# A change to a kernel

A Trainium2 kernel in raw Bass. Each change is traced through the code before it is run; then its result is given, and at the end why.

## The inputs

From the reference program:

~~~python
D_MODEL = 1024
BATCH = 1
SEQ = 1024
DEPTH = 1
N_META = 16
CHUNK = 128
Q_BLOCK = 128
PAD = CHUNK - N_META
D_SSD = 2 * D_MODEL
SSD_HEAD_DIM = 64
H_SSD = D_SSD // SSD_HEAD_DIM
SSD_GROUPS = 4
D_STATE = 128
CONV_K = 4
CONV_DIM = D_SSD + 2 * SSD_GROUPS * D_STATE
H_ATT = 16
ATT_HEAD_DIM = 64
D_ATT = H_ATT * ATT_HEAD_DIM
N_COLS = D_SSD + CONV_DIM + H_SSD + D_ATT + 3 * D_ATT + H_ATT + 2 * D_MODEL
EPS = 1e-6
PLE_DIM = 256
HEAD_DIM = 64
DIFF_HEADS = 4
DIFF_QK = 2 * HEAD_DIM
DIFF_V = 2 * HEAD_DIM
DIFF_WIDTH = DIFF_HEADS * DIFF_V
DIL_HEADS = 8
DIL_WIDTH = DIL_HEADS * HEAD_DIM
DIL_PATTERNS = ((128, 1), (512, 4), (2048, 16))
MIX_WIDTH = DIFF_WIDTH + DIL_WIDTH
NORM_EPS = 1e-6
MASK_VALUE = -1e30
IN_SPLIT_SIZES = (
    DIFF_HEADS * DIFF_QK,
    DIFF_HEADS * DIFF_QK,
    DIFF_WIDTH,
    DIL_WIDTH,
    DIL_WIDTH,
    DIL_WIDTH,
    MIX_WIDTH,
)
IN_WIDTH = sum(IN_SPLIT_SIZES)
_drawn_inputs = setup_inputs
def setup_inputs(seed=0):
    out = dict(first_inputs(seed))
    for name, value in second_inputs(seed + 1).items():
        if name != "x":
            out[name + "_2"] = value
    return out
def setup_inputs(seed=0):
    import zlib
    import numpy as np
    out = dict(_drawn_inputs(seed))
    spreads = {}
    factors = {'mix_norm_g_2': 6.635,
     'diff_q_norm_g_2': 8.0,
     'diff_k_norm_g_2': 8.0,
     'lambda_q1_2': 6.07,
     'lambda_k1_2': 4.399,
     'lambda_k2_2': 3.909,
     'diff_sub_norm_g_2': 8.0,
     'dil_q_norm_g_2': 8.0,
     'dil_k_norm_g_2': 8.0,
     'ple_norm_g_2': 8.0}
    for name, (base, spread) in spreads.items():
        noise = np.random.default_rng([zlib.crc32(name.encode()), seed]).standard_normal(out[name].shape)
        drawn = base * np.exp(spread * noise) if base else spread * noise
        out[name] = __import__('jax').numpy.asarray(drawn.astype(out[name].dtype))
    for name, factor in factors.items():
        out[name] = (out[name] * factor).astype(out[name].dtype)
    return out
~~~

## The kernel

This version passes the check below. Parts that the changes do not touch are left out, as marked.

~~~python
import concourse.bass as bass
from concourse import mybir
from contextlib import ExitStack
import math
F32 = mybir.dt.float32
F32R = mybir.dt.float32r
BF16 = mybir.dt.bfloat16
ALU = mybir.AluOpType
ACT = mybir.ActivationFunctionType
P = 128
D = 1024
T = 1024
META = 16
L = META + T
KT = D // P
CH = T // P
# ... lines 17 to 27 left out
def semaphore(nc, ctx, name):
    USED.append(ctx.enter_context(nc.semaphore(name)))
    return USED[-1]
# ... lines 31 to 40 left out
    def __init__(self, eng, sem, per=0, i=0):
        self.eng, self.sem, self.per, self.i, self.n = eng, sem, per, i, 0
# ... lines 43 to 50 left out
def gemm_k(nc, out, w_hi, w_lo, a_hi, a_lo, k, kk=KT):
    nc.tensor.matmul(out, w_hi[:, k], a_hi, start=(k == 0), stop=False)
    nc.tensor.matmul(out, w_hi[:, k], a_lo, start=False, stop=False)
    return nc.tensor.matmul(out, w_lo[:, k], a_hi, start=False, stop=(k == kk - 1))
def gemm(nc, out, w_hi, w_lo, a_hi, a_lo, kk=KT, first=True, final=True):
    for k in range(kk):
        nc.tensor.matmul(out, w_hi[:, k], a_hi(k), start=(k == 0 and first), stop=False)
        nc.tensor.matmul(out, w_hi[:, k], a_lo(k), start=False, stop=False)
        last = nc.tensor.matmul(out, w_lo[:, k], a_hi(k), start=False, stop=(k == kk - 1 and final))
    return last
# ... lines 61 to 63 left out
class Weights:
    def __init__(self, nc, ctx, name, raw_slots=4):
        self.nc, self.R = nc, raw_slots
        self.raw = ctx.enter_context(nc.sbuf_tensor(name + "_raw", [P, raw_slots, KT, P], F32))
        self.hi = ctx.enter_context(nc.sbuf_tensor(name + "_hi", [P, 2, KT, P], F32R))
        self.lo = ctx.enter_context(nc.sbuf_tensor(name + "_lo", [P, 2, KT, P], F32R))
# ... lines 70 to 75 left out
        self.used = s("_used")
# ... lines 77 to 80 left out
    def load(self, eng, i, per, n, src):
        eng.wait_ge(self.raw_free, i * per + n + 1)
        eng.dma_start(self.raw[:, n % self.R].rearrange("p k n -> p (k n)"), src).then_inc(self.loaded[n % self.R], 16)
# ... lines 84 to 94 left out
    def wait(self, eng, i, per, n):
        eng.wait_ge(self.ready, i * per + n + 1)
def norm_phase(nc, K, name, xT, cols, pieces, gain, u_hi, u_lo):
    C = cols
    with ExitStack() as ctx:
        sq = ctx.enter_context(nc.sbuf_tensor(name + "_sq", [P, 2, C], F32))
        rs = ctx.enter_context(nc.sbuf_tensor(name + "_rs", [P, C], F32))
# ... lines 102 to 104 left out
        squared, summed, rooted, inverted = s("_squared"), s("_summed"), s("_rooted"), s("_inverted")
        scaled, hi_ok, lo_ok = s("_scaled"), s("_hi"), s("_lo")
        block = ctx.enter_context(nc.Block())
        ps = K.psum
# ... lines 109 to 151 left out
        turned, copied = s("x_turned"), s("x_copied")
        ms = s("eps_set")
        block = ctx.enter_context(nc.Block())
        ps = K.psum
# ... lines 156 to 202 left out
        sb = lambda n, sh, dt=F32: ctx.enter_context(nc.sbuf_tensor(n, sh, dt))
# ... lines 204 to 217 left out
        w_in, w_split, proj, V, A, G, X, pemm, st = (s("dtf_" + n) for n in
            ["loaded", "wsplit", "projected", "dve", "act", "pool", "x", "pe", "stored"])
        block = ctx.enter_context(nc.Block())
        ps = K.psum
# ... lines 222 to 317 left out
                nc.vector.tensor_copy(sm[:, g, 2], B["sp"][:, :, h])
# ... lines 319 to 323 left out
        sb = lambda n, sh, dt=F32: ctx.enter_context(nc.sbuf_tensor(n, sh, dt))
        W = Weights(nc, ctx, "ws", 2)
# ... lines 326 to 336 left out
        par = sb("conv_par", [P, GROUPS, 38])
        s = lambda n: semaphore(nc, ctx, "s1_" + n)
        par_in, small_ok = s("par_in"), s("small_ok")
        proj_ok, raw_ok, conv_ok, silu_ok = s("proj"), s("raw"), s("conv"), s("silu")
# ... lines 341 to 344 left out
        h_ok, t_ok, y_ok, y1_ok = s("h"), s("t"), s("y"), s("y1")
        b_ok, exp_ok, xst_ok = s("btok"), s("exp"), s("xst")
        u_ok, sq_ok, norm_sum, rooted, yf_ok, stored = s("u"), s("sq"), s("normsum"), s("rooted"), s("yf"), s("stored")
        dchain = s("dve_chain")
        block = ctx.enter_context(nc.Block())
        ps = K.psum
        bank = lambda n, w=512: ps[:, 512 * n:512 * n + w]
        w_src = K.d["w_ssd"].rearrange("(g n) p k -> g n p k", g=GROUPS)
        y_dst = K.s["y"].rearrange("(g f) p t -> g f p t", g=GROUPS)
# ... lines 354 to 600 left out
        sb = lambda n, sh, dt=F32: ctx.enter_context(nc.sbuf_tensor(n, sh, dt))
        W = Weights(nc, ctx, "wo1", 4)
# ... lines 603 to 607 left out
        hi_ok, lo_ok, done, copied, stored = s("hi"), s("lo"), s("done"), s("copied"), [s("stored0"), s("stored1")]
        block = ctx.enter_context(nc.Block())
        ps = K.psum
# ... lines 611 to 668 left out
def run_passes(eng, n, one):
    with eng.Fori(0, n // 2 - 1) as i:
        one(i * 2, 0, True)
        one(i * 2 + 1, 1, True)
    one(n - 2, 0, True)
    one(n - 1, 1, False)
def fox_phase(nc, K, u_hi, u_lo):
    PAIRS = ATT_H // 2
    NB = 16
    step = [(b // 8, b % 8) for b in range(NB)]
    keys = lambda i: META + P * (i + 1)
    groups = [(b, k0, min(4, step[b][1] + 2 - k0)) for b in range(NB) for k0 in range(0, step[b][1] + 2, 4)]
    NG = len(groups)
    last_of = [max(x for x in range(NG) if groups[x][0] == b) for b in range(NB)]
    by_act = [x % 2 == 1 for x in range(NG)]
    n_act, n_dve = sum(by_act), NG - sum(by_act)
    units = [(0, a, b) for a, b in HALVES] + [(1, a, b) for a, b in THIRDS] + [(2, a, b) for a, b in THIRDS] + \
            [(3, a, b) for a, b in HALVES]
    NU, USES, PER = len(units), len(units) + 3, len(units) + 5
    items = [(u, k) for u in range(NU) for k in range(KT)] + [(NU + m, 0) for m in range(3)]
    share = lambda x: items[len(items) * x // NG:len(items) * (x + 1) // NG]
    with ExitStack() as ctx:
        sb = lambda n, sh, dt=F32: ctx.enter_context(nc.sbuf_tensor(n, sh, dt))
        W = Weights(nc, ctx, "wf", 2)
        qT, kT, vT, zT = sb("f_qT", [P, 2, T]), sb("f_kT", [P, 2, L]), sb("f_vT", [P, L]), sb("f_zT", [P, 2, T])
        vtok = sb("f_v", [P, 2, CH + 1, P])
        ncb = sb("f_decay", [P, 2, 2, L])
        S = sb("f_scores", [P, 3, L])
        pt = sb("f_pT", [P, 2, 4, P])
        otok = sb("f_o", [P, CH, P])
        yt = sb("f_y", [P, T])
        mx, nm, ls, rl = (sb(n, [P, 2, NB]) for n in ("f_max", "f_negmax", "f_sum", "f_rsum"))
        s = lambda n: semaphore(nc, ctx, "f_" + n)
        nc_in = [s("decay_in0"), s("decay_in1")]
        mm6, free6, carried = s("bank6_full"), s("bank6_free"), s("carried")
        qk_ok, ttr_ok, neg_ok, exp_ok = s("qk"), s("biased"), s("negmax"), s("exp")
        turned, copy_dve, copy_act, pv_ok = s("turned"), s("copy_dve"), s("copy_act"), s("pv")
        rl_ok, o_ok, z_ok, stored = s("rl"), s("o"), s("z"), s("stored")
        block = ctx.enter_context(nc.Block())
        ps = K.psum
        sbase = lambda i: 0 if i % 2 else 1536
        TB, FB, OB = 2560, 3072, 3584
        w_src = K.d["w_fox"].rearrange("(g n) p k -> g n p k", n=8)
        nc_src = K.s["nc"].rearrange("(g j) l -> g j l", j=4)
        def wait_copy(eng, p, x):
            if by_act[x]:
                eng.wait_ge(copy_act, p * n_act + x // 2 + 1)
            else:
                eng.wait_ge(copy_dve, p * n_dve + x // 2 + 1)
# ... lines 718 to 767 left out
            def turn(p, x):
                b, k0, n = groups[x]
                if k0 == 0:
                    pe.wait_ge(exp_ok, p * NB + b + 1)
                if x >= 1:
                    wait_copy(pe, p, x - 1)
                for m in range(n):
                    c = 0 if k0 + m == 0 else META + P * (k0 + m - 1)
                    last = nc.tensor.transpose(ps[:, TB + P * m:TB + P * (m + 1)], S[:, b % 3, c:c + P], K.ident[:, :])
                last.then_inc(turned, 1)
            def values(p, r, x):
                b, k0, n = groups[x]
                j, i = step[b]
                if k0 == 0:
                    pe.wait_ge(o_ok, p * NB + b + 1)
                wait_copy(pe, p, x)
                for m in range(n):
                    kb = k0 + m
                    rows, c = (META, CH) if kb == 0 else (P, kb - 1)
                    last = nc.tensor.matmul(ps[:, OB:OB + 64], pt[0:rows, x % 2, m], vtok[0:rows, r, c, 64 * j:64 * j + 64],
                                            start=(kb == 0), stop=(kb == i + 1))
                last.then_inc(pv_ok, 1)
# ... lines 790 to 817 left out
        def _(act):
# ... lines 819 to 832 left out
            def exps(p, r, b):
                n = keys(step[b][1])
                act.wait_ge(neg_ok, p * NB + b + 1)
                nc.scalar.activation(S[:, b % 3, 0:n], S[:, b % 3, 0:n], ACT.Exp, bias=nm[:, r, b:b + 1],
                                     accum_out=ls[:, r, b:b + 1]).then_inc(exp_ok, 1)
            def one(p, r, more):
# ... lines 839 to 857 left out
            def y_dst(p):
# ... lines 859 to 867 left out
        def _(dve):
# ... lines 869 to 872 left out
            def biased(p, r, b):
                j, i = step[b]
                n = keys(i)
                if b == 0:
                    dve.wait_ge(nc_in[r], p * 16 + 32 - 16 * r)
                dve.wait_ge(qk_ok, p * NB + b + 1)
                dve.wait_ge(turned, p * NG + last_of[b - 3] + 1 - (NG if b < 3 else 0) + NG)
                dve.sem_inc(carried, 1)
                nc.vector.tensor_tensor_reduce(out=S[:, b % 3, 0:n], in0=ps[:, sbase(i):sbase(i) + n], in1=ncb[:, r, j, 0:n],
                                               scale=0.125, scalar=-3e38, op0=ALU.add, op1=ALU.max,
                                               accum_out=mx[:, r, b:b + 1]).then_inc(ttr_ok, 1)
                dve.wait_ge(ttr_ok, p * NB + 2 * NB + b + 1)
                nc.vector.tensor_scalar(nm[:, r, b:b + 1], mx[:, r, b:b + 1], -1.0, None, ALU.mult).then_inc(neg_ok, 1)
            def one(p, r, more):
# ... lines 887 to 907 left out
            def output(p, r, b):
                j, i = step[b]
                dve.wait_ge(exp_ok, p * NB + b + 1)
                nc.vector.reciprocal(rl[:, r, b:b + 1], ls[:, r, b:b + 1]).then_inc(rl_ok, 1)
                dve.wait_ge(rl_ok, p * NB + b + 1)
                dve.wait_ge(pv_ok, p * NG + last_of[b] + 1)
                nc.vector.tensor_scalar(otok[:, i, 64 * j:64 * j + 64], ps[:, OB:OB + 64], rl[:, r, b:b + 1], None,
                                        ALU.mult).then_inc(o_ok, 1)
# ... lines 916 to 918 left out
def merge_phase(nc, K, u_hi, u_lo):
    with ExitStack() as ctx:
        sb = lambda n, sh, dt=F32: ctx.enter_context(nc.sbuf_tensor(n, sh, dt))
        W = Weights(nc, ctx, "wm", 3)
# ... lines 923 to 926 left out
        bias = sb("m_bias", [P, 2 * KT])
# ... lines 928 to 930 left out
        stored = [s("stored0"), s("stored1")]
        block = ctx.enter_context(nc.Block())
        ps = K.psum
        w_src = K.d["w_merge"].rearrange("(g n) p k -> g n p k", n=6)
        def store(act, f):
            act.wait_ge(m_ok, f + 1)
            act.dma_start(K.s["merged"][f], pssd[:, f % 2]).then_inc(stored[f % 2], 16)
            if f + 2 < KT:
                act.wait_ge(stored[f % 2], 16 * (f // 2 + 1))
                act.dma_start(pssd[:, f % 2], K.s["pssd"][f + 2]).then_inc(p_in[f % 2], 16)
# ... lines 941 to 1026 left out
def linear_phase(nc, K, name, src, w_src, dst, raw_slots=4):
    with ExitStack() as ctx:
        sb = lambda n, sh, dt=F32: ctx.enter_context(nc.sbuf_tensor(name + n, sh, dt))
        W = Weights(nc, ctx, name + "w", raw_slots)
# ... lines 1031 to 1035 left out
        ps = K.psum
# ... lines 1037 to 1066 left out
        def _(act):
# ... lines 1068 to 1070 left out
            for u in range(2 * KT):
                act.wait_ge(unit, u + 1)
                nc.scalar.activation(dst[:, u // 2, 512 * (u % 2):512 * (u % 2 + 1)], ps[:, 512 * (u % 8):512 * (u % 8 + 1)],
                                     ACT.Copy).then_inc(copied, 1)
# ... lines 1075 to 1079 left out
def residual_phase(nc, K, o, gain, xr):
    with ExitStack() as ctx:
        sb = lambda n, sh, dt=F32: ctx.enter_context(nc.sbuf_tensor(n, sh, dt))
        sq, rs = sb("r_sq", [P, 2, T]), sb("r_rs", [P, T])
        s = lambda n: semaphore(nc, ctx, "r_" + n)
        x_in, squared, summed, rooted, inv, scaled, added = (s(n) for n in ["xin", "squared", "summed", "rooted", "inv", "scaled", "added"])
        block = ctx.enter_context(nc.Block())
        ps = K.psum
# ... lines 1088 to 1091 left out
        def _(act):
            for k in range(KT):
                if k >= 2:
                    act.wait_ge(summed, k - 1)
                nc.scalar.activation(sq[:, k % 2], o[:, k], ACT.Square).then_inc(squared, 1)
            act.wait_ge(summed, KT)
            for h in range(2):
                nc.scalar.activation(rs[:, 512 * h:512 * (h + 1)], ps[:, 512 * h:512 * (h + 1)], ACT.Sqrt, scale=1.0 / D,
                                     bias=K.eps[:, 0:1]).then_inc(rooted, 1)
        @block.tensor
        def _(pe):
            for k in range(KT):
                pe.wait_ge(squared, k + 1)
                for h in range(2):
                    last = nc.tensor.matmul(ps[:, 512 * h:512 * (h + 1)], K.ones[:, :], sq[:, k % 2, 512 * h:512 * (h + 1)],
                                            start=(k == 0), stop=(k == KT - 1))
                last.then_inc(summed, 1)
        @block.vector
        def _(dve):
            dve.wait_ge(rooted, 2)
            nc.vector.reciprocal(rs[:, :], rs[:, :]).then_inc(inv, 1)
            dve.wait_ge(inv, 1)
            for k in range(KT):
                nc.vector.scalar_tensor_tensor(o[:, k], o[:, k], gain[:, k:k + 1], rs[:, :], ALU.mult, ALU.mult).then_inc(scaled, 1)
            dve.wait_ge(x_in, 16)
            for k in range(KT):
                dve.wait_ge(scaled, k + 1)
                nc.vector.tensor_tensor(xr[:, k], xr[:, k], o[:, k], ALU.add).then_inc(added, 1)
def mixer_phase(nc, K, name, dil, u_hi, u_lo):
    NPASS, NB, NI = 4, 16, 8
# ... lines 1122 to 1160 stand in the diff
            sp.dma_start(dist[:, :], K.d["dist"]).then_inc(par_in, 16)
            if dil:
# ... lines 1163 to 1171 stand in the diff
                for n in range(4):
                    W.split(pool, h, 4, n)
# ... lines 1174 to 1380 stand in the diff
        sb = lambda n, sh: ctx.enter_context(nc.sbuf_tensor("lam_" + n, sh, F32))
        v, pr, e, par = sb("v", [P, 4, 64]), sb("pr", [P, 2, 64]), sb("e", [P, 2]), sb("par", [P, 3])
        s = lambda n: semaphore(nc, ctx, "lam_" + n)
        v_in, V, A = s("in"), s("dve"), s("act")
        block = ctx.enter_context(nc.Block())
        @block.sync
        def _(sp):
            sp.dma_start(v[:, :, :].rearrange("p a b -> p (a b)"), K.d["lambdas"].to_broadcast([P, 256])).then_inc(v_in, 16)
            sp.dma_start(par[:, :], K.d["par_diff"]).then_inc(v_in, 16)
        @block.scalar
        def _(act):
            act.wait_ge(V, 2)
            nc.scalar.activation(e[:, :], e[:, :], ACT.Exp).then_inc(A, 1)
        @block.vector
        def _(dve):
            ch = Chain(dve, V)
            dve.wait_ge(v_in, 32)
            vv = v[:, :, :].rearrange("p (a b) n -> p a b n", b=2)
# ... lines 1399 to 1401 left out
            ch.link(nc.vector.tensor_tensor(K.neglam[:, :], e[:, 1:2], e[:, 0:1], ALU.subtract))
            ch.link(nc.vector.tensor_scalar(K.neglam[:, :], K.neglam[:, :], -LAM0, None, ALU.add))
            ch.link(nc.vector.tensor_scalar(K.outgain[:, :], par[:, 2:3], 1.0 - LAM0, None, ALU.mult))
def add_phase(nc, K, xr, o):
    with ExitStack() as ctx:
        added = semaphore(nc, ctx, "added2")
        block = ctx.enter_context(nc.Block())
        @block.vector
        def _(dve):
            for k in range(KT):
                nc.vector.tensor_tensor(xr[:, k], xr[:, k], o[:, k], ALU.add).then_inc(added, 1)
def final_phase(nc, K, u_hi, u_lo, xr):
    with ExitStack() as ctx:
        sb = lambda n, sh, dt=F32: ctx.enter_context(nc.sbuf_tensor("g_" + n, sh, dt))
        W = Weights(nc, ctx, "gw", 4)
        p_in = sb("p", [P, CH, 2 * P])
        pT, p_hi, p_lo = sb("pT", [P, 2, T]), sb("p_hi", [P, 2, T], F32R), sb("p_lo", [P, 2, T], F32R)
        pw, pw_hi, pw_lo = sb("pw", [P, KT, 2 * P]), sb("pw_hi", [P, KT, 2, P], F32R), sb("pw_lo", [P, KT, 2, P], F32R)
        gate = sb("gate", [P, T])
        ot = sb("out", [P, 2, CH, P])
        s = lambda n: semaphore(nc, ctx, "g_" + n)
        in_p, in_w, pturn, p_ok, p_hi_ok, p_lo_ok, w_hi_ok, w_lo_ok = (s(n) for n in
            ["in_p", "in_w", "pturn", "p_ok", "p_hi", "p_lo", "w_hi", "w_lo"])
        gate_mm, ple_mm, sig_ok, prod_ok, sum_ok, turned, copied = (s(n) for n in
            ["gate_mm", "ple_mm", "sig", "prod", "sum", "turned", "copied"])
        stored = [s("stored0"), s("stored1")]
        block = ctx.enter_context(nc.Block())
        ps = K.psum
# ... lines 1430 to 1462 left out
        def _(pe):
# ... lines 1464 to 1472 left out
            def turn(f):
                pe.wait_ge(sum_ok, f + 1)
                for h in range(2):
                    if f >= 1:
                        pe.wait_ge(copied, 2 * f + h - 1)
                    for m in range(4):
                        last = nc.tensor.transpose(ps[:, 2048 + 512 * h + P * m:2048 + 512 * h + P * (m + 1)],
                                                   xr[:, f, 512 * h + P * m:512 * h + P * (m + 1)], K.ident[:, :])
                    last.then_inc(turned, 1)
# ... lines 1482 to 1529 left out
def program(nc, d, s):
    K = Kernel(d, s)
    with ExitStack() as top:
        sb = lambda n, sh, dt=F32: top.enter_context(nc.sbuf_tensor(n, sh, dt))
        K.psum = top.enter_context(nc.psum_tensor("psum", [P, 4096], F32))
        K.ident, K.tri, K.ones = sb("ident", [P, P]), sb("tri", [P, P]), sb("ones", [P, P])
        K.identb, K.maskb = sb("identb", [P, P], BF16), sb("maskb", [P, P], BF16)
        K.eps = sb("eps", [P, 1])
        K.mask = sb("mask", [P, P])
        K.pairs = sb("pairs", [P, P])
        K.neglam, K.outgain = sb("neglam", [P, 1]), sb("outgain", [P, 1])
        K.gains = sb("gains", [P, 4 * KT])
        with ExitStack() as one:
            sb1 = lambda n, sh, dt=F32: one.enter_context(nc.sbuf_tensor(n, sh, dt))
            u_hi, u_lo = sb1("u_hi", [P, KT, L], F32R), sb1("u_lo", [P, KT, L], F32R)
# ... lines 1545 to 1597 left out
def kernel(**inputs):
# ... lines 1599 to 1602 left out
    I = {k: np.asarray(v) for k, v in inputs.items()}
    g = lambda n: I[n][0]
    A = {}
# ... lines 1606 to 1640 left out
    dist = np.abs(np.arange(P)[:, None] + (T - P) - np.arange(2 * T - P)[None, :])
# ... lines 1642 to 1650 left out
    for n, a in A.items():
        a = np.ascontiguousarray(a)
        arrays["in_" + n] = a
        ins[n] = (nc.dram_tensor("in_" + n, a.shape, mb.dt.from_np(a.dtype), kind="ExternalInput").ap())
    ins["out"] = nc.dram_tensor("out_0", (1, T, D), F32, kind="ExternalOutput").ap()
# ... lines 1656 to 1664 left out
~~~

## The check

Each version is built for the chip and then run in the instruction-level simulator with its race detector on. The run must end, and the outputs must be finite and agree with the reference within bounds. A version can fail by a data race, a semaphore race, a deadlock, NaN or inf, wrong values, a read of memory that it has not written, or a refusal by the build. The simulator fills memory that was never written with NaN and refuses most reads of bytes that still belong to an earlier tile. The race detector takes semaphore waits and drains, with what follows from them, as order. Queue order serves between TensorE's matmuls and transposes, except in the row-tile case below; on another engine it does not order a compute instruction's write after an earlier compute instruction's read, whatever the distance. It also counts as data races, when nothing orders them, two engines on one PSUM bank and 32-partition quadrant, reads included; two matmuls from different row tiles of one tiling mode into one bank and quadrant; and two Pool instructions in which different Q7 cores both read or both write the same 16 partitions, the cores being counted from each operand's start partition. A wait on an engine's compute instruction covers its earlier compute instructions. Most reads of SBUF or PSUM bytes last written under another tensor's name are refused, padding included.

## Change 1, to the kernel above

~~~diff
--- before.py
+++ after.py
@@ -1122,39 +1122,57 @@
     step = [(b // 8, b % 8) for b in range(NB)] if dil else [(b % 2, b // 2) for b in range(NB)]
     LEN = 2 * T - P
     NT = NB if dil else NI
+    SPR = NB // NT
+    NS = 3 if dil else 4
     VW = 64 if dil else P
+    NG = 2 * NT
+    by_act = [x % 2 == 1 or not dil for x in range(NG)]
+    n_act, n_dve = sum(by_act), NG - sum(by_act)
+    units = [(t, 512 * h, 512 * (h + 1)) for t in range(4) for h in range(2)]
+    NU, USES, PER = len(units), len(units) + 2, len(units) + 4
+    SUMS = 10
+    items = []
+    for u in range(NU):
+        items += [(u, k) for k in range(4)] + ([(SUMS + u - 1, 0)] if 1 <= u <= 4 else []) + [(u, k) for k in range(4, KT)]
+    items += [(NU, 0), (NU + 1, 0)]
+    TAIL = 9
+    body, tail = items[:-TAIL], items[-TAIL:]
+    share = lambda x: body[len(body) * x // NG:len(body) * (x + 1) // NG]
     with ExitStack() as ctx:
         sb = lambda n, sh, dt=F32: ctx.enter_context(nc.sbuf_tensor(name + n, sh, dt))
         W = Weights(nc, ctx, name + "w", 2)
-        qk, vT, zT = sb("_qk", [P, 2, T]), sb("_vT", [P, T]), sb("_zT", [P, T])
-        vtok = sb("_v", [P, CH, P])
+        qk = sb("_qk", [P, 2, 2, T])
+        vT, zT = sb("_vT", [P, T]), sb("_zT", [P, 2, T])
+        vtok = sb("_v", [P, 2, CH, P])
         dist = sb("_dist", [P, LEN])
         count = sb("_count", [P, LEN]) if dil else None
-        bias = sb("_bias", [P, 2 if dil else 1, LEN])
-        slopes = sb("_slopes", [P, 8])
-        par = sb("_par", [P, 3])
-        S = sb("_scores", [P, 4, T])
-        sq, rs = S[:, 0:2], S[:, 2:4]
+        bias = sb("_bias", [P, LEN])
+        slopes, par = sb("_slopes", [P, 8]), sb("_par", [P, 3])
+        S = sb("_scores", [P, NS, T])
+        sq = sb("_sq", [P, 2, 512])
         pt = sb("_pT", [P, 2, 4, P])
         otok = sb("_o", [P, CH, P])
         osq = sb("_osq", [P, P])
-        yt = vT
-        mx, nm, ls, rl = (sb(n, [P, NB]) for n in ("_max", "_negmax", "_sum", "_rsum"))
-        oss, ors = sb("_oss", [P, NI]), sb("_ors", [P, NI])
-        s = lambda n: semaphore(nc, ctx, name + n)
-        par_in, proj, proj_ok, squared, summed, rooted, inv, qk_ready = (s("_" + n) for n in
-            ["par", "proj", "proj_ok", "squared", "summed", "rooted", "inv", "qk_ready"])
-        vturn, v_ok, bias_ok, qk_ok, ttr_ok, neg_ok, exp_ok, carried = (s("_" + n) for n in
-            ["vturn", "v_ok", "bias_ok", "qk_ok", "ttr", "neg", "exp", "carried"])
-        turned, pt0, pt1, pv_ok, rl_ok, part_ok, w_ok, o_ok, ss_ok, or_ok, on_ok, oturn, y_ok, stored = (s("_" + n) for n in
-            ["turned", "pt0", "pt1", "pv", "rl", "part", "w", "o", "ss", "or", "on", "oturn", "y", "stored"])
+        mx, nm, ls, rl = (sb(n, [P, 2, NB]) for n in ("_max", "_negmax", "_sum", "_rsum"))
+        oss = sb("_oss", [P, NI])
+        s = lambda n: semaphore(nc, ctx, name + "_" + n)
+        par_in, mm6, free6, squared, summed, logged, rooted, normed = (s(n) for n in
+            ["par", "bank6_full", "bank6_free", "squared", "summed", "logged", "rooted", "normed"])
+        bias_ok, qk_ok, ttr_ok, neg_ok, exp_ok, carried = (s(n) for n in ["bias", "qk", "biased", "negmax", "exp", "carried"])
+        turned, copy_act, copy_dve, pv_ok, rl_ok, part_ok, w_ok, o_ok, ss_ok, on_ok, z_ok = (s(n) for n in
+            ["turned", "copy_act", "copy_dve", "pv", "rl", "part", "w", "o", "ss", "on", "z"])
+        stored = [s("stored0"), s("stored1")]
         block = ctx.enter_context(nc.Block())
         ps = K.psum
+        TB, SB, FB, OB = 2048, 2560, 3072, 3584
         w_src = (K.d["w_dil"] if dil else K.d["w_diff"]).rearrange("(g n) p k -> g n p k", g=NPASS)
         tile0 = 4 if dil else 0
-        y_dst = K.s["mix"]
-        units = [(t, 512 * h, 512 * (h + 1)) for t in range(4) for h in range(2)]
         n_par = 4 if dil else 3
+        def wait_copy(eng, p, x):
+            if by_act[x]:
+                eng.wait_ge(copy_act, p * n_act + sum(by_act[:x]) + 1)
+            else:
+                eng.wait_ge(copy_dve, p * n_dve + x - sum(by_act[:x]) + 1)
         @block.sync
         def _(sp):
             W.credits_raw(sp)
@@ -1163,9 +1181,18 @@
                 sp.dma_start(count[:, :], K.d["count"]).then_inc(par_in, 16)
             sp.dma_start(slopes[:, :], K.d["slopes_dil"] if dil else K.d["slopes_diff"]).then_inc(par_in, 16)
             sp.dma_start(par[:, :], K.d["par_dil"] if dil else K.d["par_diff"]).then_inc(par_in, 16)
-            with sp.Fori(0, NPASS) as h:
+            def store(p):
+                sp.wait_ge(free6, p * PER + PER + (USES if p + 1 < NPASS else 0) + 3)
+                sp.dma_start(K.s["mix"][tile0 + p], zT[:, p % 2]).then_inc(stored[p % 2], 16)
+            for p in range(NPASS):
                 for n in range(4):
-                    W.load(sp, h, 4, n, w_src[h, n])
+                    if n == 2 and p >= 2:
+                        store(p - 2)
+                    W.load(sp, p, 4, n, w_src[p, n])
+            store(NPASS - 2)
+            store(NPASS - 1)
+            for r in range(2):
+                sp.wait_ge(stored[r], 16 * NPASS // 2 + 16)
         @block.gpsimd
         def _(pool):
             with pool.Fori(0, NPASS) as h:
@@ -1174,207 +1201,268 @@
         @block.tensor
         def _(pe):
             W.credits_used(pe)
-            with pe.Fori(0, NPASS) as h:
-                pe.wait_ge(y_ok, h * 2 + 2)
-                for u, (t, a, b) in enumerate(units):
-                    if u % 2 == 0:
-                        W.wait(pe, h, 4, t)
-                    if u >= 4:
-                        pe.wait_ge(proj_ok, h * 8 + u - 3)
-                    gemm(nc, ps[:, 512 * (u % 4):512 * (u % 4 + 1)], W.hi[:, t % 2], W.lo[:, t % 2],
-                         lambda k: u_hi[:, k, a:b], lambda k: u_lo[:, k, a:b]).then_inc(proj, 1)
-                    if u % 2 == 1:
-                        pe.wait_ge(proj, h * 8 + u + 1)
-                        pe.sem_inc(W.used, 1)
-                    if u in (3, 5):
-                        m = (u - 3) // 2
-                        pe.wait_ge(squared, h * 2 + m + 1)
-                        for f in range(2):
-                            last = nc.tensor.matmul(ps[:, 2048 + 1024 * m + 512 * f:2048 + 1024 * m + 512 * (f + 1)], K.pairs[:, :],
-                                                    sq[:, m, 512 * f:512 * (f + 1)], start=True, stop=True)
-                        last.then_inc(summed, 1)
-                pe.wait_ge(proj_ok, h * 8 + 6)
-                pe.wait_ge(rooted, h * 2 + 2)
-                for c in range(CH):
-                    last = nc.tensor.transpose(ps[:, 2048 + P * c:2048 + P * (c + 1)], vT[:, P * c:P * (c + 1)], K.ident[:, :])
-                last.then_inc(vturn, 1)
-                pe.wait_ge(proj_ok, h * 8 + 8)
-                pe.wait_ge(qk_ready, h * 2 + 2)
-                def scores(b):
-                    j, i = step[b]
-                    if b >= 2:
-                        pe.wait_ge(ttr_ok, h * NB + b - 1)
-                    for f in range(2):
-                        last = nc.tensor.matmul(ps[:, 1024 * (b % 2) + 512 * f:1024 * (b % 2) + 512 * (f + 1)],
-                                                qk[64 * j:64 * j + 64, 0, P * i:P * (i + 1)],
-                                                qk[64 * j:64 * j + 64, 1, 512 * f:512 * (f + 1)], start=True, stop=True)
-                    last.then_inc(qk_ok, 1)
-                def turn(r, g):
-                    x = 2 * r + g
-                    slot = r % 4 if dil else 2 * r % 4
-                    if g == 0:
-                        pe.wait_ge(exp_ok if dil else w_ok, h * NT + r + 1)
-                    if r >= 1:
-                        pe.wait_ge(pt1 if g else pt0, h * NT + r)
+            def project(p, r, item):
+                u, k = item
+                if u >= SUMS:
+                    n = u - SUMS
+                    pe.wait_ge(logged, p * 4 + n + 1)
+                    pe.wait_ge(squared, p * 4 + n + 1)
+                    nc.tensor.matmul(ps[:, SB:SB + 512], K.pairs[:, :], sq[:, n % 2], start=True, stop=True).then_inc(summed, 1)
+                    return
+                if k == 0:
+                    pe.wait_ge(free6, p * PER + u + 1)
+                if u < NU:
+                    t, a, b = units[u]
+                    if k == 0 and u % 2 == 0:
+                        W.wait(pe, p, 4, t)
+                    last = gemm_k(nc, ps[:, FB:FB + b - a], W.hi[:, t % 2], W.lo[:, t % 2], u_hi[:, k, a:b], u_lo[:, k, a:b], k)
+                    if k == KT - 1:
+                        last.then_inc(mm6, 1)
+                else:
                     for m in range(4):
-                        last = nc.tensor.transpose(ps[:, 2048 + 512 * g + P * m:2048 + 512 * g + P * (m + 1)],
-                                                   S[:, slot, 512 * g + P * m:512 * g + P * (m + 1)], K.ident[:, :])
-                    last.then_inc(turned, 1)
-                def values(r, g):
-                    j = step[r][0] if dil else 0
-                    if g == 0 and r >= 1:
-                        pe.wait_ge(o_ok, h * NT + r)
-                    pe.wait_ge(pt1 if g else pt0, h * NT + r + 1)
+                        c = 4 * (u - NU) + m
+                        last = nc.tensor.transpose(ps[:, FB + P * m:FB + P * (m + 1)], vT[:, P * c:P * (c + 1)], K.ident[:, :])
+                    last.then_inc(mm6, 1)
+            def scores(p, r, b):
+                j, i = step[b]
+                pe.wait_ge(ttr_ok, p * NB + b + 1)
+                if b == 0:
+                    pe.wait_ge(normed, p * 4 + 6)
+                for f in range(2):
+                    last = nc.tensor.matmul(ps[:, 1024 * (b % 2) + 512 * f:1024 * (b % 2) + 512 * (f + 1)],
+                                            qk[64 * j:64 * j + 64, r, 0, P * i:P * (i + 1)],
+                                            qk[64 * j:64 * j + 64, r, 1, 512 * f:512 * (f + 1)], start=True, stop=True)
+                last.then_inc(qk_ok, 1)
+            def turn(p, x):
+                rd, g = x // 2, x % 2
+                if g == 0:
+                    pe.wait_ge(exp_ok if dil else w_ok, p * NT + rd + 1)
+                if x >= 1:
+                    wait_copy(pe, p, x - 1)
+                for m in range(4):
+                    last = nc.tensor.transpose(ps[:, TB + P * m:TB + P * (m + 1)],
+                                               S[:, rd * SPR % NS, 512 * g + P * m:512 * g + P * (m + 1)], K.ident[:, :])
+                last.then_inc(turned, 1)
+            def values(p, r, x):
+                rd, g = x // 2, x % 2
+                j = step[rd][0] if dil else 0
+                if g == 0:
+                    pe.wait_ge(o_ok, p * NT + rd + 1)
+                wait_copy(pe, p, x)
+                for m in range(4):
+                    last = nc.tensor.matmul(ps[:, OB:OB + VW], pt[:, x % 2, m], vtok[:, r, 4 * g + m, 64 * j:64 * j + VW],
+                                            start=(g == 0 and m == 0), stop=(g == 1 and m == 3))
+                last.then_inc(pv_ok, 1)
+            def one(p, r, more):
+                for x in range(NG):
+                    turn(p, x)
+                    if x % 2 == 0:
+                        for b in range(x // 2 * SPR + 2, x // 2 * SPR + 2 + SPR):
+                            if b < NB:
+                                scores(p, r, b)
+                    if more:
+                        for item in share(x):
+                            project(p + 1, 1 - r, item)
+                    if x >= 1:
+                        values(p, r, x - 1)
+                values(p, r, NG - 1)
+                if more:
+                    scores(p + 1, 1 - r, 0)
+                    scores(p + 1, 1 - r, 1)
+                    for item in tail:
+                        project(p + 1, 1 - r, item)
+                if dil:
+                    pe.wait_ge(o_ok, p * NT + NT + 1)
+                else:
+                    pe.wait_ge(on_ok, p + 1)
+                for hf in range(2):
+                    pe.wait_ge(free6, p * PER + PER + (USES if more else 0) + hf + 1)
                     for m in range(4):
-                        last = nc.tensor.matmul(ps[:, 3072:3072 + VW], pt[:, g, m], vtok[:, 4 * g + m, 64 * j:64 * j + VW],
-                                                start=(g == 0 and m == 0), stop=(g == 1 and m == 3))
-                    last.then_inc(pv_ok, 1)
-                scores(0)
-                scores(1)
-                pe.wait_ge(v_ok, h + 1)
-                for r in range(NT):
-                    nxt = [r + 2] if dil else [2 * r + 2, 2 * r + 3]
-                    turn(r, 0)
-                    turn(r, 1)
-                    if nxt[0] < NB:
-                        scores(nxt[0])
-                    values(r, 0)
-                    if len(nxt) > 1 and nxt[1] < NB:
-                        scores(nxt[1])
-                    values(r, 1)
-                for hf in range(2):
-                    pe.wait_ge(o_ok if dil else on_ok, h * NT + NT if dil else h + 1)
-                    for m in range(4):
-                        last = nc.tensor.transpose(ps[:, 512 * hf + P * m:512 * hf + P * (m + 1)], otok[:, 4 * hf + m], K.ident[:, :])
-                    last.then_inc(oturn, 1)
+                        last = nc.tensor.transpose(ps[:, FB + P * m:FB + P * (m + 1)], otok[:, 4 * hf + m], K.ident[:, :])
+                    last.then_inc(mm6, 1)
+            for item in items:
+                project(0, 0, item)
+            scores(0, 0, 0)
+            scores(0, 0, 1)
+            pe.wait_ge(free6, USES + 1)
+            pe.sem_inc(mm6, 2)
+            run_passes(pe, NPASS, one)
         @block.scalar
         def _(act):
-            with act.Fori(0, NPASS) as h:
-                for u, (t, a, b) in enumerate(units):
-                    if u == 4:
-                        act.wait_ge(stored, h * 16 + 16)
-                    act.wait_ge(proj, h * 8 + u + 1)
-                    dst = [qk[:, 0, a:b], qk[:, 1, a:b], vT[:, a:b], zT[:, a:b]][t]
-                    nc.scalar.activation(dst, ps[:, 512 * (u % 4):512 * (u % 4 + 1)], ACT.Silu if t == 3 else ACT.Copy).then_inc(proj_ok, 1)
-                    if u in (1, 3):
-                        m = u // 2
-                        act.wait_ge(proj_ok, h * 8 + u + 1)
-                        nc.scalar.activation(sq[:, m], qk[:, m], ACT.Square).then_inc(squared, 1)
-                    if u == 5:
-                        for m in range(2):
-                            act.wait_ge(summed, h * 2 + m + 1)
-                            nc.scalar.activation(rs[:, m], ps[:, 2048 + 1024 * m:3072 + 1024 * m], ACT.Sqrt, scale=1.0 / 64,
-                                                 bias=K.eps[:, 0:1]).then_inc(rooted, 1)
-                act.wait_ge(vturn, h + 1)
-                nc.scalar.activation(vtok[:, :, :].rearrange("p c n -> p (c n)"), ps[:, 2048:3072], ACT.Copy).then_inc(v_ok, 1)
-                def exps(b):
-                    act.wait_ge(neg_ok, h * NB + b + 1)
-                    nc.scalar.activation(S[:, b % 4], S[:, b % 4], ACT.Exp, bias=nm[:, b:b + 1],
-                                         accum_out=ls[:, b:b + 1]).then_inc(exp_ok, 1)
-                def copy(r, g):
-                    act.wait_ge(turned, h * 2 * NT + 2 * r + g + 1)
-                    if r >= 1:
-                        act.wait_ge(pv_ok, h * 2 * NT + 2 * r - 1 + g)
-                    nc.scalar.activation(pt[:, g].rearrange("p m n -> p (m n)"), ps[:, 2048 + 512 * g:2048 + 512 * (g + 1)],
-                                         ACT.Copy).then_inc(pt1 if g else pt0, 1)
-                exps(0)
-                exps(1)
-                for r in range(NT):
-                    if not dil:
-                        copy(r, 0)
-                    copy(r, 1)
-                    for b in ([r + 2] if dil else [2 * r + 2, 2 * r + 3]):
-                        if b < NB:
-                            exps(b)
-                    if not dil:
-                        act.wait_ge(o_ok, h * NT + r + 1)
-                        nc.scalar.activation(osq[:, :], otok[:, r], ACT.Square, accum_out=oss[:, r:r + 1]).then_inc(ss_ok, 1)
-                        act.wait_ge(ss_ok, h * (NT + 1) + r + 1)
+            act.sem_inc(free6, 1)
+            act.sem_inc(logged, 1)
+            def serve(p, r, item):
+                u, k = item
+                if u >= SUMS:
+                    n = u - SUMS
+                    act.wait_ge(summed, p * 4 + n + 1)
+                    nc.scalar.activation(sq[:, n % 2], ps[:, SB:SB + 512], ACT.Ln, scale=1.0 / 64, bias=K.eps[:, 0:1]).then_inc(logged, 1)
+                    act.wait_ge(logged, p * 4 + n + 2)
+                    nc.scalar.activation(sq[:, n % 2], sq[:, n % 2], ACT.Exp, scale=-0.5).then_inc(rooted, 1)
+                elif u >= NU:
+                    act.wait_ge(mm6, p * PER + u + 1)
+                    c = 4 * (u - NU)
+                    nc.scalar.activation(vtok[:, r, c:c + 4].rearrange("p c n -> p (c n)"), ps[:, FB:FB + 512], ACT.Copy).then_inc(free6, 1)
+                elif k == KT - 1:
+                    act.wait_ge(mm6, p * PER + u + 1)
+                    t, a, b = units[u]
+                    if u % 2 == 1:
+                        act.sem_inc(W.used, 1)
+                    if u < 4:
+                        act.wait_ge(normed, p * 4 + u - 2 + 1 + 2)
+                        nc.scalar.activation(sq[:, u % 2], ps[:, FB:FB + 512], ACT.Square).then_inc(squared, 1)
+                    if u == 6:
+                        act.wait_ge(stored[r], p * 8 - 8 * r + 16)
+                    dst = [qk[:, r, 0, a:b], qk[:, r, 1, a:b], vT[:, a:b], zT[:, r, a:b]][t]
+                    nc.scalar.activation(dst, ps[:, FB:FB + 512], ACT.Copy).then_inc(free6, 1)
+            def exps(p, r, b):
+                act.wait_ge(neg_ok, p * NB + b + 1)
+                nc.scalar.activation(S[:, b % NS], S[:, b % NS], ACT.Exp, bias=nm[:, r, b:b + 1],
+                                     accum_out=ls[:, r, b:b + 1]).then_inc(exp_ok, 1)
+            def output_squares(p, rd):
+                act.wait_ge(o_ok, p * NT + rd + 2)
+                nc.scalar.activation(osq[:, :], otok[:, rd], ACT.Square, accum_out=oss[:, rd:rd + 1]).then_inc(ss_ok, 1)
+                act.wait_ge(ss_ok, p * (NT + 2) + rd + 1)
+            def one(p, r, more):
+                for x in range(NG):
+                    if by_act[x]:
+                        act.wait_ge(turned, p * NG + x + 1)
+                        if x >= 2:
+                            act.wait_ge(pv_ok, p * NG + x - 1)
+                        nc.scalar.activation(pt[:, x % 2].rearrange("p m n -> p (m n)"), ps[:, TB:TB + 512], ACT.Copy).then_inc(copy_act, 1)
+                    if x % 2 == 0:
+                        for b in range(x // 2 * SPR + 2, x // 2 * SPR + 2 + SPR):
+                            if b < NB:
+                                exps(p, r, b)
+                    elif not dil and x >= 3:
+                        output_squares(p, x // 2 - 1)
+                    if more:
+                        for item in share(x):
+                            serve(p + 1, 1 - r, item)
+                if more:
+                    exps(p + 1, 1 - r, 0)
+                    exps(p + 1, 1 - r, 1)
                 if not dil:
-                    nc.scalar.activation(oss[:, :], oss[:, :], ACT.Sqrt, scale=1.0 / P, bias=K.eps[:, 0:1]).then_inc(ss_ok, 1)
-                act.wait_ge(y_ok, h * 2 + 4)
-                act.dma_start(y_dst[tile0:tile0 + 4][h], yt[:, :]).then_inc(stored, 16)
-            act.wait_ge(stored, 16 * NPASS + 16)
+                    output_squares(p, NT - 1)
+                    nc.scalar.activation(oss[:, :], oss[:, :], ACT.Ln, scale=1.0 / P, bias=K.eps[:, 0:1]).then_inc(ss_ok, 1)
+                    act.wait_ge(ss_ok, p * (NT + 2) + NT + 1)
+                    nc.scalar.activation(oss[:, :], oss[:, :], ACT.Exp, scale=-0.5).then_inc(ss_ok, 1)
+                if more:
+                    for item in tail:
+                        serve(p + 1, 1 - r, item)
+                act.wait_ge(free6, p * PER + PER + (USES if more else 0) + 1)
+                nc.scalar.activation(zT[:, r], zT[:, r], ACT.Silu).then_inc(z_ok, 1)
+            for item in items:
+                serve(0, 0, item)
+            act.wait_ge(free6, USES + 1)
+            act.sem_inc(free6, 2)
+            exps(0, 0, 0)
+            exps(0, 0, 1)
+            run_passes(act, NPASS, one)
         @block.vector
         def _(dve):
-            dve.sem_inc(y_ok, 2)
-            dve.sem_inc(stored, 16)
+            dve.sem_inc(ttr_ok, 2)
+            dve.sem_inc(normed, 2)
+            dve.sem_inc(o_ok, 1)
+            for r in range(2):
+                dve.sem_inc(stored[r], 16)
             dve.wait_ge(par_in, 16 * n_par)
             stt, tt = nc.vector.scalar_tensor_tensor, nc.vector.tensor_tensor
-            with dve.Fori(0, NPASS) as h:
-                for m in range(2 if dil else 1):
+            def norm(p, r, item):
+                u, k = item
+                if u >= SUMS:
+                    n = u - SUMS
+                    t, a, b = units[n]
+                    dve.wait_ge(rooted, p * 4 + n + 1)
+                    stt(qk[:, r, t, a:b], qk[:, r, t, a:b], par[:, t:t + 1], sq[:, n % 2], ALU.mult, ALU.mult).then_inc(normed, 1)
+            def biased(p, r, b):
+                j, i = step[b]
+                if b == 0 or (dil and b == 8):
+                    at = slopes[:, bass.ds(p * 2 + j if dil else p, 1)]
+                    dve.wait_ge(ttr_ok, p * NB + b + 2)
                     if dil:
-                        stt(bias[:, m], dist[:, :], slopes.rearrange("p (h m) -> p h m", m=2)[:, h, m:m + 1], count[:, :],
-                            ALU.mult, ALU.add).then_inc(bias_ok, 1)
+                        stt(bias[:, :], dist[:, :], at, count[:, :], ALU.mult, ALU.add).then_inc(bias_ok, 1)
                     else:
-                        nc.vector.tensor_scalar(bias[:, m], dist[:, :], slopes[:, bass.ds(h, 1)], None, ALU.mult).then_inc(bias_ok, 1)
-                for m in range(2):
-                    dve.wait_ge(rooted, h * 2 + m + 1)
-                    nc.vector.reciprocal(rs[:, m], rs[:, m]).then_inc(inv, 1)
-                    dve.wait_ge(inv, h * 2 + m + 1)
-                    dve.wait_ge(squared, h * 2 + m + 1)
-                    stt(qk[:, m], qk[:, m], par[:, m:m + 1], rs[:, m], ALU.mult, ALU.mult).then_inc(qk_ready, 1)
-                dve.wait_ge(bias_ok, h + 1 if not dil else h * 2 + 2)
-                def biased(b):
-                    j, i = step[b]
-                    dve.wait_ge(qk_ok, h * NB + b + 1)
-                    if b >= 4:
-                        r = b - 4 if dil else b // 2 - 2
-                        dve.wait_ge(turned, h * 2 * NT + 2 * r + 2)
+                        nc.vector.tensor_scalar(bias[:, :], dist[:, :], at, None, ALU.mult).then_inc(bias_ok, 1)
+                    dve.wait_ge(bias_ok, p * 2 + j + 1 if dil else p + 1)
+                dve.wait_ge(qk_ok, p * NB + b + 1)
+                if b >= NS:
+                    rd = (b - NS) // SPR
+                    dve.wait_ge(turned, p * NG + 2 * rd + 2)
+                dve.sem_inc(carried, 1)
+                o = T - P - P * i
+                nc.vector.tensor_tensor_reduce(out=S[:, b % NS], in0=ps[:, 1024 * (b % 2):1024 * (b % 2 + 1)],
+                                               in1=bias[:, o:o + T], scale=0.125, scalar=-3e38,
+                                               op0=ALU.add, op1=ALU.max, accum_out=mx[:, r, b:b + 1]).then_inc(ttr_ok, 1)
+                dve.wait_ge(ttr_ok, p * NB + b + 3)
+                nc.vector.tensor_scalar(nm[:, r, b:b + 1], mx[:, r, b:b + 1], -1.0, None, ALU.mult).then_inc(neg_ok, 1)
+            def inverse(p, r, b):
+                dve.wait_ge(exp_ok, p * NB + b + 1)
+                nc.vector.reciprocal(rl[:, r, b:b + 1], ls[:, r, b:b + 1]).then_inc(rl_ok, 1)
+            def mix(p, r, rd):
+                b = 2 * rd
+                inverse(p, r, b)
+                inverse(p, r, b + 1)
+                dve.wait_ge(rl_ok, p * NB + b + 2)
+                nc.vector.tensor_scalar(S[:, (b + 1) % 4], S[:, (b + 1) % 4], rl[:, r, b + 1:b + 2], K.neglam[:, 0:1],
+                                        ALU.mult, ALU.mult).then_inc(part_ok, 1)
+                dve.wait_ge(part_ok, p * NT + rd + 1)
+                stt(S[:, b % 4], S[:, b % 4], rl[:, r, b:b + 1], S[:, (b + 1) % 4], ALU.mult, ALU.add).then_inc(w_ok, 1)
+            def output(p, r, rd):
+                if dil:
+                    j, i = step[rd]
+                    inverse(p, r, rd)
+                    dve.wait_ge(rl_ok, p * NB + rd + 1)
+                    dve.wait_ge(pv_ok, p * NG + 2 * rd + 2)
+                    nc.vector.tensor_scalar(otok[:, i, 64 * j:64 * j + 64], ps[:, OB:OB + 64], rl[:, r, rd:rd + 1], None,
+                                            ALU.mult).then_inc(o_ok, 1)
+                else:
+                    dve.wait_ge(pv_ok, p * NG + 2 * rd + 2)
                     dve.sem_inc(carried, 1)
-                    o = T - P - P * i
-                    nc.vector.tensor_tensor_reduce(out=S[:, b % 4], in0=ps[:, 1024 * (b % 2):1024 * (b % 2 + 1)],
-                                                   in1=bias[:, j if dil else 0, o:o + T], scale=0.125, scalar=-3e38,
-                                                   op0=ALU.add, op1=ALU.max, accum_out=mx[:, b:b + 1]).then_inc(ttr_ok, 1)
-                    dve.wait_ge(ttr_ok, h * NB + b + 1)
-                    nc.vector.tensor_scalar(nm[:, b:b + 1], mx[:, b:b + 1], -1.0, None, ALU.mult).then_inc(neg_ok, 1)
-                def inverse(b):
-                    dve.wait_ge(exp_ok, h * NB + b + 1)
-                    nc.vector.reciprocal(rl[:, b:b + 1], ls[:, b:b + 1]).then_inc(rl_ok, 1)
-                def mix(r):
-                    b = 2 * r
-                    inverse(b)
-                    inverse(b + 1)
-                    dve.wait_ge(rl_ok, h * NB + b + 2)
-                    nc.vector.tensor_scalar(S[:, (b + 1) % 4], S[:, (b + 1) % 4], rl[:, b + 1:b + 2], K.neglam[:, 0:1],
-                                            ALU.mult, ALU.mult).then_inc(part_ok, 1)
-                    dve.wait_ge(part_ok, h * NT + r + 1)
-                    stt(S[:, b % 4], S[:, b % 4], rl[:, b:b + 1], S[:, (b + 1) % 4], ALU.mult, ALU.add).then_inc(w_ok, 1)
-                biased(0)
-                biased(1)
-                for r in range(NT):
-                    j, i = step[r] if dil else (0, r)
-                    if dil:
-                        dve.wait_ge(turned, h * 2 * NT + 2 * r + 1)
-                        if r >= 1:
-                            dve.wait_ge(pv_ok, h * 2 * NT + 2 * r - 1)
-                        nc.vector.tensor_copy(pt[:, 0].rearrange("p m n -> p (m n)"), ps[:, 2048:2560]).then_inc(pt0, 1)
-                    else:
-                        mix(r)
-                    for b in ([r + 2] if dil else [2 * r + 2, 2 * r + 3]):
-                        if b < NB:
-                            biased(b)
-                    if dil:
-                        inverse(r)
-                        dve.wait_ge(rl_ok, h * NB + r + 1)
-                        dve.wait_ge(pv_ok, h * 2 * NT + 2 * r + 2)
-                        nc.vector.tensor_scalar(otok[:, i, 64 * j:64 * j + 64], ps[:, 3072:3136], rl[:, r:r + 1], None,
-                                                ALU.mult).then_inc(o_ok, 1)
-                    else:
-                        dve.wait_ge(pv_ok, h * 2 * NT + 2 * r + 2)
-                        nc.vector.tensor_copy(otok[:, i], ps[:, 3072:3072 + P]).then_inc(o_ok, 1)
+                    nc.vector.tensor_copy(otok[:, rd], ps[:, OB:OB + P]).then_inc(o_ok, 1)
+            def one(p, r, more):
+                for x in range(NG):
+                    rd = x // 2
+                    if not by_act[x]:
+                        dve.wait_ge(turned, p * NG + x + 1)
+                        if x >= 2:
+                            dve.wait_ge(pv_ok, p * NG + x - 1)
+                        nc.vector.tensor_copy(pt[:, x % 2].rearrange("p m n -> p (m n)"), ps[:, TB:TB + 512]).then_inc(copy_dve, 1)
+                    if x % 2 == 0:
+                        for b in range(rd * SPR + 2, rd * SPR + 2 + SPR):
+                            if b < NB:
+                                biased(p, r, b)
+                        if rd >= 1:
+                            output(p, r, rd - 1)
+                    elif not dil and rd + 1 < NT:
+                        mix(p, r, rd + 1)
+                    if more and x >= 1:
+                        for item in share(x - 1):
+                            norm(p + 1, 1 - r, item)
+                output(p, r, NT - 1)
+                if more:
+                    biased(p + 1, 1 - r, 0)
+                    biased(p + 1, 1 - r, 1)
+                    if not dil:
+                        mix(p + 1, 1 - r, 0)
                 if not dil:
-                    dve.wait_ge(ss_ok, h * (NT + 1) + NT + 1)
-                    nc.vector.reciprocal(ors[:, :], oss[:, :]).then_inc(or_ok, 1)
-                    dve.wait_ge(or_ok, h + 1)
-                    tt(otok[:, :, :], otok[:, :, :], ors[:, :].unsqueeze(2).to_broadcast([P, NI, P]), ALU.mult).then_inc(on_ok, 1)
+                    dve.wait_ge(ss_ok, p * (NT + 2) + NT + 2)
+                    tt(otok[:, :, :], otok[:, :, :], oss[:, :].unsqueeze(2).to_broadcast([P, NI, P]), ALU.mult).then_inc(on_ok, 1)
+                dve.wait_ge(z_ok, p + 1)
                 for hf in range(2):
                     c = slice(512 * hf, 512 * (hf + 1))
-                    dve.wait_ge(oturn, h * 2 + hf + 1)
+                    dve.wait_ge(mm6, p * PER + PER + (USES if more else 0) + hf + 1)
                     if dil:
-                        tt(yt[:, c], ps[:, c], zT[:, c], ALU.mult).then_inc(y_ok, 1)
+                        tt(zT[:, r, c], ps[:, FB:FB + 512], zT[:, r, c], ALU.mult).then_inc(free6, 1)
                     else:
-                        stt(yt[:, c], ps[:, c], K.outgain[:, 0:1], zT[:, c], ALU.mult, ALU.mult).then_inc(y_ok, 1)
+                        stt(zT[:, r, c], ps[:, FB:FB + 512], K.outgain[:, 0:1], zT[:, r, c], ALU.mult, ALU.mult).then_inc(free6, 1)
+            for item in items:
+                norm(0, 0, item)
+            biased(0, 0, 0)
+            biased(0, 0, 1)
+            if not dil:
+                mix(0, 0, 0)
+            run_passes(dve, NPASS, one)
 def lambda_phase(nc, K):
     LAM0 = 0.8 - 0.6 * math.exp(0.0)
     with ExitStack() as ctx:
~~~

### Trace

1. Hunks in order.
 - Constants: adds `NS`, `NG`, `by_act`, `items`, `tail`, `share`.
 - Tiles: `qk`, `zT`, `vtok` and the statistics get two pass slots. `bias` shrinks to one, `S` to `NS` slots, `sq` becomes its own tile.
 - PSUM: scores in banks 0-3, `TB` 4, `SB` 5, `FB` 6, `OB` 7.
 - Sync: stores from `zT`, Python pass loop, `stored` split in two.
 - Tensor, scalar, vector: pass p+1 projected inside pass p through `project`/`serve`/`norm`. Among the new counters are `mm6`, `free6`, `logged`, `normed`. Sqrt and reciprocal become Ln and Exp, and Silu is deferred.

2. Item lists. Eight units of 8 items, four sums and two transposes make 70. `TAIL = 9` takes (7,1)..(7,7),(8,0),(9,0), so body is 61. The sums (10..13,0) sit at indices 12, 21, 30, 39. The vector loop runs `share(x - 1)` for x>=1 and so never runs `share(NG-1)`. Is a norm lost? For NG=16 that share is 57..60, for NG=32 it is 59..60. Both hold only units 6 and 7, which `norm` ignores.

3. `free6` with PER=12, USES=10. It starts at 1, and ten serves make 11. `act.wait_ge(free6, USES + 1)`, then +2 gives 13. Pass 1 unit 0 waits 12+0+1=13, and after ten it is 23. Output hf=0 waits 0+12+10+1=23, hf=1 waits 24, and the vector engine leaves 25, which is what `store(0)` waits for (12+10+3). After passes 1 and 2 it is 37 and 49. Pass 3 with `more` false waits 48+1=49 and 50, leaving 51 = 36+12+3. All agree. Can ACT and DVE increments cross? DVE increments follow `mm6`, whose transposes follow `free6` at 23. ACT's next increment follows PE work that waited for 25. Ordered.

4. `mm6`: ten, then `pe.sem_inc(mm6, 2)` after the `free6` wait, so 12. Pass 1 serves wait 13..22, and the output waits 23, 24. In pass 3, mm6 is 48 and the waits are 49, 50. The sequencer increment cannot run ahead of a matmul, since the wait before it proves them done.

5. `sq` chain. `Square` for u waits `normed >= 4p+u+1` with 2 seeded: u=0 of pass 0 needs 1. u=2 needs 3, the norm of n=0 that reads slot 0. At p=1, u=0 needs 5, the norm of n=2. PE waits `logged` 4p+n+1 (the previous Ln has left `SB`) and `squared`. Ln waits `summed` before overwriting what PE read, and Exp waits `logged` 4p+n+2. The norm waits `rooted`, whose ACT instruction is after the `qk` copy of that unit (unit n completes before item SUMS+n), so `qk` is written first. Closed, with one slot reused every two units.

6. Could the lag of `norm` deadlock? For diff, (2,7) is index 25, in share 6. It needs norm 0, index 12, share 3, run by DVE at x=4. (3,7), index 34, share 9, needs norm 1 from share 5, run at x=6. DVE at x=4 first does `output(1)`, needing `pv_ok` from PE at x=4, whose project items there depend on nothing newer than share 4. No cycle. Shares in dil are finer with the same separation.

7. Score ring. `scores` waits `ttr_ok >= pNB+b+1` with 2 seeded, so b=2 needs `biased(0)`. Next pass b=0 needs pNB+17, which is `biased(p,14)`. These waits also order row tile j=0 against j=1 in dil, where scores 6 and 8 share banks 0 and 1.

8. `S` ring. Dil has 3 slots: `biased(3)` at x=2 waits `turned >= 2`. Diff has 4: b=4,5 wait `turned >= 2`. For b below NS in a new pass no `turned` wait exists; is slot 0 still being read? `biased(p+1,0)` follows `output(p,r,NT-1)`, which waits `pv_ok` pNG+NG, a PE instruction after the last turn. A wait on a compute instruction covers its engine's earlier ones. Own reads in `mix` are covered through `w_ok` to PE to `turned`.

9. `bias`, now single. The rewrite at dil b=8 waits `ttr_ok >= pNB+10`: 2 seeded plus 8 reductions, all readers done. At b=0 it is pNB+2, again all. `bias_ok` counts 2p+j+1 and p+1, matching one write each.

10. `pt` and `TB`. Turn x waits copy x-1; copy x waits `pv_ok` pNG+x-1, thus values x-2. For x=0,1 `turned` follows the previous pass's values. `wait_copy` for dil gives ACT x//2+1 and DVE x/2+1, right. `OB`: values of rd wait `o_ok` pNT+rd+1 with 1 seeded, so rd evacuations have been made.

11. `vtok[:, r]` is written by ACT in items 8 and 9; does PE's `values` wait for it? PE waited `free6 >= 23` at the end of the previous pass (11 for pass 0), covering both copies. `vT` for item (8,0) is covered by the wait for unit 7's release.

12. End of a diff pass. `ss_ok` is 10 per pass: eight squares, Ln waited at 9, Exp at 10, and the vector wait pass·10+10. `output_squares` runs rd 0..6 at x=3..15, then 7. DVE's `mix(p+1,0)` needs `exps(p+1,0..1)`, which ACT issues before `output_squares(NT-1)`. Those need `scores(p+1,·)`, issued by PE before tail and before `on_ok`. PE tail waits ACT's tail, which comes after those `exps` and needs `output(NT-1)`, earlier on DVE. No cycle. `osq` rewriting is held by each `ss_ok` wait.

13. `zT` and stores. `Silu` waits `free6` 23, after its own copies. DVE waits `z_ok` p+1. Serve of u=6 waits `stored[r]` p*8-8r+16: 16, 16, 32, 32. `store(0)` sits before load (2,2), and waits 25, reached at the end of pass 0; unit 6 of pass 2 runs in pass 1. The final wait is 48 = 16+2·16. `W.used` is now raised by ACT after `mm6`, so after the weights' last reader; the bodies of `credits_used` and `split` are left out.

14. Space, dil, bytes: W 24576, qk 16384, vT 4096, zT 8192, vtok 8192, dist/count/bias 23040, S 12288, sq, pt and otok 12288, remainder about 1100: 110156. With u pair 65536 and `xr` 32768 if both are resident at width T (those lines are left out), and constants 3212, that is 211672, against about 208 KiB. The Trainium skill's SBUF page gives about 208 KiB usable, so it fits by about 1.2 KB on that reading. Diff is 3584 smaller.

15. Values and legality. exp(-0.5·ln(sum/64+eps)) equals the removed reciprocal root, and likewise 1/128 for the outputs. `Silu` still precedes the multiply. Each vector instruction has at most one PSUM input, and all start at partition 0. `FB` accumulation is interleaved only with other banks, which fits the PSUM page's rule that `first_mm` clears one bank.

16. Nothing failing was found. The riskiest access is the rewrite of `S` slot 0 at the pass boundary, closed by the `pv_ok` wait in `output`. What remains is the narrow space and the unseen allocation lines. The forecast is a pass.

Verdict before the run: it passes the check (chance of passing: 82 in 100).

### Result

The version passed the check.

## Why change 1 passed

A near version failed with a data race:

~~~text
RaceCondition: Single-core race (core 0)
READ(md_qk) without proper synchronization with prior op WRITE(md_qk) which is DVE instruction #1744, but this READ is only synchronized with DVE instructions through #1743.
[cut]
~~~

From that version to this one:

~~~diff
--- before.py
+++ after.py
@@ -1228,5 +1228,5 @@
                 pe.wait_ge(ttr_ok, p * NB + b + 1)
                 if b == 0:
-                    pe.wait_ge(normed, p * 4 + 4)
+                    pe.wait_ge(normed, p * 4 + 6)
                 for f in range(2):
                     last = nc.tensor.matmul(ps[:, 1024 * (b % 2) + 512 * f:1024 * (b % 2) + 512 * (f + 1)],
~~~

The easiest place to break is the first read of `qk` by `scores` for block 0. `dve.sem_inc(normed, 2)` seeds the counter, and each pass then adds four norms: n=0 and 1 for the query half, n=2 and 3 for the key half. All four are done only at p*4 + 2 + 4, which is `pe.wait_ge(normed, p * 4 + 6)`. Block 0 reads keys 0 to 1023, so it needs n=2 and n=3.

The near version's `p * 4 + 4` admits PE after n=1. Its message names a READ of `md_qk` unordered with DVE write #1744, covered only through #1743. The write is likely the n=2 norm, read by the first half of the score matmul.

By the code, the exposed place is pass 0. There `norm(0, 0, item)` runs the norms in a row, and the seeded `ttr_ok` wait orders nothing. In later passes `values` has already waited on `o_ok`, whose increment comes after the next pass's fourth norm on DVE.

The rule comes from the check and the message: a semaphore wait on an engine's compute instruction covers that instruction and its earlier compute instructions, not later ones. The chip side was not run.

The trace in hindsight. The forecast was right, but the deciding line was never tested. Step 5 counts `normed` only for `Square` ("u=0 of pass 0 needs 1") and stops at the `sq` slots. Step 7 tests only the `ttr_ok` wait of `scores`. The line `p * 4 + 6` appears in no step, and step 16 ranks "the rewrite of `S` slot 0" as the riskiest access. Step 14 rested on left-out allocation lines ("if both are resident at width T"), and step 13 on the unprinted bodies of `credits_used` and `split`. The result settles that the program fits and that those waits satisfy the checker.

To carry over. When a counter is seeded and a consumer is moved ahead into a software pipeline, recount the consumer's wait as seed plus every write it reads. Do so especially in the prologue, where waits that cover it in later passes may be missing.
